# A change to a kernel

A Trainium2 kernel in Tile. Each change is traced through the code before it is run; then its result is given, and at the end why.

## The inputs

From the reference program:

~~~python
D_MODEL = 1024
BATCH = 1
SEQ = 512
DEPTH = 2
GRID_W = 64
CTX_LEN = 256
N_MIXERS = 3
Q_BLOCK = 128
ROPE_THETA = 10000.0
NORM_EPS = 1e-6
N_MOD = 6
MLA_HEADS = 8
MLA_Q_LORA = 512
MLA_KV_LORA = 256
MLA_NOPE = 128
MLA_ROPE = 64
MLA_V = 128
CONV_WIDTH = 3
CONV_DIM = D_MODEL
GQA_HEADS = 16
GQA_KV_HEADS = 8
GQA_HEAD_DIM = 128
MOE_GROUPS = 4
MOE_EXPERTS_PER_GROUP = 8
MOE_EXPERTS = MOE_GROUPS * MOE_EXPERTS_PER_GROUP
MOE_TOP_K = 2
MOE_FF = 512
MOE_BLOCK = 128
kernel_name = "hybrid_mla_conv_gqa_hier_moe_dit"
~~~

The reference program's inputs, by name, type and shape:

~~~text
x: float32 [1, 512, 1024]
c: float32 [1, 1024]
ctx: float32 [1, 256, 1024]
c_ctx: float32 [1024]
w_mod: float32 [2, 1024, 6144]
b_mod: float32 [2, 6144]
norm_mix_g: float32 [2, 1024]
norm_ffn_g: float32 [2, 1024]
mla_w_dq: float32 [1, 1024, 512]
mla_g_q: float32 [1, 512]
mla_w_uq: float32 [1, 512, 1536]
mla_w_dkv: float32 [1, 1024, 320]
mla_g_kv: float32 [1, 256]
mla_w_ukv: float32 [1, 256, 2048]
mla_w_o: float32 [1, 1024, 1024]
conv_w_in: float32 [1, 1024, 3072]
conv_w: float32 [1, 3, 1024]
conv_w_out: float32 [1, 1024, 1024]
gqa_w_qkv: float32 [0, 1024, 4096]
gqa_q_norm_g: float32 [0, 128]
gqa_k_norm_g: float32 [0, 128]
gqa_w_o: float32 [0, 2048, 1024]
moe_w_group: float32 [2, 1024, 4]
moe_b_group: float32 [2, 4]
moe_w_expert: float32 [2, 1024, 32]
moe_b_expert: float32 [2, 32]
moe_w_gate: float32 [2, 32, 1024, 512]
moe_w_up: float32 [2, 32, 1024, 512]
moe_w_down: float32 [2, 32, 512, 1024]
final_norm_g: float32 [1024]
~~~

## The kernel

This version passes the check below. Parts that the changes do not touch are left out, as marked.

~~~python
from contextlib import ExitStack
import numpy as np
import concourse.bass as bass
import concourse.tile as tile
from concourse import mybir
from concourse._compat import with_exitstack
F32 = mybir.dt.float32
F32R = mybir.dt.float32r
BF16 = mybir.dt.bfloat16
I32 = mybir.dt.int32
AF = mybir.ActivationFunctionType
ALU = mybir.AluOpType
AX = mybir.AxisListType.X
PSUM = bass.MemoryType.PSUM
P = 128
D = 1024
SEQ = 512
# ... lines 18 to 26 left out
EXPERTS = 32
GROUPS = 4
PER = 8
FF = 512
SLOTS = 64
# ... lines 32 to 34 left out
NTAB = 5
C_ID = 0
C_IOTA = C_ID + P
# ... lines 38 to 49 left out
def _constants():
# ... lines 51 to 62 left out
    for t in range(4):
        for a in range(2):
            at = t * 32 + a * half
            k[:, C_COST + at:C_COST + at + half] = cos[a, t * P:(t + 1) * P]
            k[:, C_SINT + at:C_SINT + at + half] = sin[a, t * P:(t + 1) * P]
# ... lines 68 to 74 left out
def backbone(ctx: ExitStack, tc: tile.TileContext, A, out):
    nc = tc.nc
    sync, act, dve, pool, pe = nc.sync, nc.scalar, nc.vector, nc.gpsimd, nc.tensor
    keep = ctx.enter_context(tc.tile_pool(name="keep", bufs=1))
# ... lines 79 to 87 left out
    def split(hi, lo, src, lo_engine=dve):
        act.copy(hi, src)
        lo_engine.tensor_sub(lo, src, hi.bitcast(F32))
# ... lines 91 to 103 left out
    for r in range(2):
        act.activation(cond[:, :, r], craw[:, r, :], AF.Silu)
# ... lines 106 to 124 left out
    ident = kc[:, C_ID:C_ID + P]
    iota = kc[:, C_IOTA:C_IOTA + SEQ]
# ... lines 127 to 133 left out
    R = keep.tile([P, 4, EXPERTS, NTAB], BF16, name="R")
    posm = keep.tile([P, 4, EXPERTS], F32, name="posm")
    novi = keep.tile([1, EXPERTS], I32, name="novi")
    wayi = keep.tile([1, EXPERTS], I32, name="wayi")
# ... lines 138 to 141 left out
    def mod_product(mps, mv, j, first, last):
        for i in range(4):
            pe.matmul(mps[32 * i:32 * i + 32, :], cond[:, j, :], mv[:, i // 2, i % 2],
                      start=first, stop=last, tile_position=(0, 32 * i))
    def mod_finish(psum, macc, l, g):
        nr = 2 if (l, g) == (0, 0) else 1
        tps = psum.tile([P, 4, P], F32, tag="s1", name=f"mtp{l}{g}")
        for q in range(4):
            pe.transpose(tps[:, q, :], macc[:, :, q], ident)
# ... lines 151 to 163 left out
    def mod_steps(psum, wacc, l, v, h, blk, by_pool):
# ... lines 165 to 169 left out
        def step(j):
            w, c = mv[j // 4][:, j % 4], lat[:, j:j + 1]
            if j == 0:
                act.activation(wacc, w, AF.Identity, scale=c)
            elif by_pool:
                if j % 2:
                    dve.tensor_scalar_mul(w, w, c)
                else:
                    act.activation(w, w, AF.Identity, scale=c)
# ... lines 179 to 181 left out
        def finish():
            ps = psum.tile([P, 8], F32, tag="s1", name=f"mps{l}{v}{h}")
            wv = wacc.rearrange("k (p j) -> k p j", j=8)
            hs = slice(64 * h, 64 * h + 64)
            for j in range(8):
                pe.matmul(ps[hs, j:j + 1], wv[:, :, j], ones[:, :1], start=True, stop=True, tile_position=(0, 64 * h))
# ... lines 188 to 191 left out
    def diag_rows(diag, col, engine=dve):
        engine.tensor_mul(diag.rearrange("k (p j) -> k p j", j=8),
                       ident.unsqueeze(2).to_broadcast([P, P, 8]),
# ... lines 195 to 208 left out
    def sq_sum(dst, src, width, junk):
        act.activation(junk[:, :width], src, AF.Square, accum_out=dst)
    def norms(srcs, junk):
# ... lines 212 to 217 left out
        def step(i):
            at = 10 * (i // 2) + i % 2
            sq_sum(nrm[:, at:at + 1], srcs[i], D, junk(i))
# ... lines 221 to 223 left out
    def keep_clock(psum, tag, n, name, after=None):
        ps = psum.tile([P, 512], F32, tag=tag, name=f"idle{name}")
        if after is not None:
            pe.matmul(ps[:, :P], ones, after, start=True, stop=True)
        for i in range(n):
            pe.matmul(ps, tri_b, tri_b.unsqueeze(1).to_broadcast([P, 4, P]), start=True, stop=True)
    def transposed(tp, src):
        v = src.rearrange("t (p j) -> t j p", j=8)
        for j in range(8):
            pe.transpose(tp[j // 4][:, j % 4, :], v[:, j, :], ident)
    STEPS = SEQ // SLOTS + 1
    gates = {(l, e, i): None for l in range(DEPTH) for e in range(EXPERTS) for i in range(4)}
    downs = {}
    def load_gates(l, n, big):
        e, h, w = n // 4, n % 4 // 2, ("moe_w_gate", "moe_w_up")[n % 2]
        if e < EXPERTS:
            b = (ozblk if n % 11 in (2, 3) else big)(f"gu{l}_{n}", F32).rearrange("p (j f) -> p j f", j=4)
            sync.dma_start(b, A[w][l, e].rearrange("(p j) f -> p j f", j=8)[:, 4 * h:4 * h + 4, :])
            gates[l, e, n % 4] = b
    def load_down(l, e):
        if e < EXPERTS:
            downs[l, e] = []
            for h in range(2):
                b = wblk(f"d{l}_{e}_{h}").rearrange("p (q f) -> p q f", q=2)
                sync.dma_start(b, A["moe_w_down"][l, e][256 * h:256 * h + 256].rearrange("(q p) f -> p q f", q=2))
                downs[l, e].append(b)
    def wo_half(w, nm, dh, rawblk, blk):
# ... lines 251 to 258 left out
        def make(kh, k):
# ... lines 260 to 262 left out
            s = slice(k * 512, (k + 1) * 512)
# ... lines 264 to 268 left out
    def out_projection(psum, sp, l, hi, lo, halves, x, big, within, per_tile, begun):
# ... lines 270 to 273 left out
        for dh in range(2):
            wh, wl = halves[dh]
            for t in range(4):
                ps, done = begun.get(n) or (psum.tile([P, 512], F32, tag="s1", name=f"op{l}{dh}{t}"), [])
                for k in range(len(done), 8):
                    s = slice(k % 4 * 512, (k % 4 + 1) * 512)
# ... lines 280 to 282 left out
                if n == len(begun) // 2:
                    for h in range(2):
                        gps = psum.tile([P, 512], F32, tag="s1", name=f"g1ps{l}{h}")
                        pe.matmul(gps, ones, diag[:, h * 512:(h + 1) * 512], start=True, stop=True)
                        act.copy(g1[:, h * 512:(h + 1) * 512], gps)
                    diag_rows(diag, mcol[:, l, 5, 0, :], pool)
                if n == 3:
                    gps = psum.tile([P, 512], F32, tag="s1", name=f"g2ps{l}")
                    for h in range(2):
                        pe.matmul(gps[64 * h:64 * h + 64, :], ones[:, :64], diag[:, h * 512:(h + 1) * 512],
                                  start=True, stop=True, tile_position=(0, 64 * h))
                    act.copy(diag[:, :512], gps)
# ... lines 295 to 304 left out
    def router_parts(psum, sp, l, x, big):
        NL = GROUPS + EXPERTS
# ... lines 307 to 318 left out
        tb = big(f"rtmp{l}")
        dve.memset(tb[:, :1], 0.0)
        fparts = [big(f"fp{l}{i}", BF16).rearrange("p (w f) -> p w f", w=4) for i in range(3)]
        def part(t, w):
            return (fparts[t][:, w] if t < 3 else fparts[w][:, 3]).rearrange("k (j p) -> k j p", j=8)
        def weights():
# ... lines 325 to 328 left out
            act.copy(dg[:NL, 0:1], ps[:NL, 0:1])
            dve.tensor_scalar_mul(dg[:NL], ident[:NL, :NL], dg[:NL, 0:1])
# ... lines 331 to 333 left out
        def shifts():
# ... lines 335 to 337 left out
            act.copy(shr, ps)
        def square(t):
            if t == 0:
                hold["xn"] = big(f"xn{l}").rearrange("p (b f) -> p b f", b=2)
                hold["fT"] = tb[:, D:].rearrange("p (j t) -> p j t", j=8)
# ... lines 343 to 347 left out
        def parts_of(t, w):
            v = hold["xn"][:, t % 2].rearrange("k (p j) -> k j p", j=8)
            act.copy(part(t, w), v)
            if w < 2:
                (dve if w and t < 2 else pool).tensor_sub(v, v, part(t, w))
# ... lines 353 to 355 left out
        def turned(t):
            tp, fT = hold[t], hold["fT"]
            act.copy(fT[:, :4], tp[0])
            dve.tensor_copy(fT[:, 4:], tp[1])
        def logits(t):
# ... lines 361 to 365 left out
            act.copy(lT[:NL], ps[:NL])
        def logits_turn(t):
            lT = hold["lT", t]
            pt = hold["pt", t] = psum.tile([P, NL], F32, tag="s1", name=f"lgt{l}{t}")
            pe.transpose(pt, lT[:NL], ident[:NL, :NL])
        def logits_out(t):
            dve.scalar_tensor_tensor(lg[:, t, :], hold["pt", t], hold["r", t], shr, op0=ALU.mult, op1=ALU.add)
        def exp_tables():
            act.activation(nrm[:, 31:], ones[:, :1], AF.Exp)
        def route():
            at = [0]
            def new(*shape):
                n = int(np.prod(shape))
                v = tb[:, at[0]:at[0] + n]
                at[0] += n
                if len(shape) == 2:
                    v = v.rearrange("p (a b) -> p a b", b=shape[1])
                elif len(shape) == 3:
# ... lines 384 to 406 left out
            keep_clock(psum, "s1", 18, f"a{l}")
            cmp = new(EXPERTS, STEPS)[:1]
            th, tw = new(STEPS)[:1], new(STEPS)[:1]
            dve.tensor_scalar(th, iota[:1, :STEPS], SLOTS / 2, SLOTS / 2, op0=ALU.mult, op1=ALU.add)
            dve.tensor_scalar(tw, iota[:1, :STEPS], float(SLOTS), -float(SLOTS), op0=ALU.mult, op1=ALU.add)
# ... lines 412 to 436 left out
            keep_clock(psum, "s1", 12, f"q{l}", q.rearrange("p a b -> p (a b)"))
            dve.tensor_reduce(k, q, axis=AX, op=ALU.min)
            dve.tensor_tensor(gh, ig, wide(gk, GROUPS), op=ALU.is_equal)
            dve.tensor_tensor(o[0], ie, wide(k, PER), op=ALU.is_equal)
# ... lines 441 to 446 left out
            dve.tensor_tensor(o[1], ie, wide(k, PER), op=ALU.is_equal)
            dve.tensor_add(q, o[0], o[1])
            asg = sp.tile([P, 4, EXPERTS], BF16, tag="asg", name=f"asg{l}")
            ghe = gh.unsqueeze(3).to_broadcast([P, 4, GROUPS, PER])
            dve.tensor_mul(asg.rearrange("p t (g e) -> p t g e", g=GROUPS), deep(q), ghe)
            pp = psum.tile([P, 4, EXPERTS], F32, tag="s1", name=f"pp{l}")
            for t in range(4):
                for u in range(t + 1):
                    pe.matmul(pp[:, t, :], tri_b if u == t else ones_b, asg[:, u, :], start=u == 0, stop=u == t)
            cp = psum.tile([1, EXPERTS], F32, tag="s1", name=f"cp{l}")
            for u in range(4):
                pe.matmul(cp, ones_b[:, :1], asg[:, u, :], start=u == 0, stop=u == 3)
            keep_clock(psum, "s1", 10, f"b{l}")
            dve.tensor_reduce(gk, gq, axis=AX, op=ALU.add)
            w = [new(4, GROUPS), new(4, GROUPS)]
            for i in range(2):
                dve.tensor_mul(q, ep, o[i])
                dve.tensor_reduce(w[i].rearrange("p t g -> p (t g)"), q, axis=AX, op=ALU.add)
            p1 = new(4, EXPERTS)
            dve.scalar_tensor_tensor(p1, pp, 1.0, asg, op0=ALU.add, op1=ALU.mult)
            dve.tensor_scalar_add(posm, p1, -1.0)
            cs = new(EXPERTS)[:1]
            act.copy(cs, cp)
            def rest():
                dve.tensor_tensor(cmp, cs.unsqueeze(2).to_broadcast([1, EXPERTS, STEPS]),
                                  th.unsqueeze(1).to_broadcast([1, EXPERTS, STEPS]), op=ALU.is_gt)
                dve.tensor_reduce(cs, cmp, axis=AX, op=ALU.add)
                dve.tensor_copy(novi, cs)
                dve.tensor_scalar_min(cs, cs, 4.0)
                dve.tensor_copy(wayi, cs)
                ws_ = new(4, GROUPS)
                dve.tensor_add(ws_, w[0], w[1])
                dve.reciprocal(ws_, ws_)
                dve.tensor_mul(ws_, ws_, gh)
                dve.tensor_mul(ws_, ws_, wide(gk, GROUPS))
                for i in range(2):
                    dve.tensor_mul(w[i], w[i], ws_)
                    dve.tensor_mul(o[i], o[i], wide(w[i].rearrange("p t g -> p (t g)"), PER))
                dve.tensor_add(q, o[0], o[1])
                left = q.rearrange("p (t g) e -> p t (g e)", g=GROUPS)
                for n in range(3):
                    dve.tensor_copy(R[:, :, :, 2 + n], left)
                    if n < 2:
                        dve.tensor_sub(left, left, R[:, :, :, 2 + n])
                act.activation(cs, cs, AF.Silu)
            return rest
        return square, root, scaled, parts_of, turn, turned, logits, logits_turn, logits_out, route, part, weights, shifts, exp_tables
    def moe(l, x, big, part, weights, gain, start, step, ahead=lambda i: None):
        with ExitStack() as st:
            psum = st.enter_context(tc.tile_pool(name=f"mps{l}", bufs=1, space=PSUM))
            mp = st.enter_context(tc.tile_pool(name=f"mp{l}", bufs=1))
            tA, tB = ozblk(f"mA{l}", F32), ozblk(f"mB{l}", F32)
# ... lines 499 to 505 stand in the diff
            tab = mp.tile([P, EXPERTS + 2, 2], F32, name=f"tab{l}")
            tabh = mp.tile([P, EXPERTS, 2], F32, name=f"tabh{l}")
            sel = mp.tile([P, 2], F32, name=f"sel{l}")
            NB = 2
            def onehot(pos, first, nb, tag):
                pt = mp.tile([P, 4, nb, SLOTS], BF16, tag=f"pt{nb}", bufs=nb, name=f"pt{l}_{tag}")
                dve.tensor_tensor(pt, pos.unsqueeze(3).to_broadcast([P, 4, nb, SLOTS]),
                                  iota[:, first:first + SLOTS].unsqueeze(1).unsqueeze(1).to_broadcast([P, 4, nb, SLOTS]),
                                  op=ALU.is_equal)
                return pt
            def table(pt, r, nb, c0, tag, n=SLOTS):
                tb = psum.tile([P, nb, NTAB], F32, tag="xt", name=f"tb{l}_{tag}")
                for i in range(nb):
                    for t in range(4):
                        for h in range(P // n):
                            pe.matmul(tb[n * h:n * h + n, i, :], pt[:, t, i, :n], r[:, t, i, :],
                                      start=t == 0, stop=t == 3, tile_position=(0, n * h))
                cc = slice(c0, c0 + nb)
# ... lines 524 to 570 stand in the diff
            def weighted(y, tw, onehots=True, lo_engine=pool):
                dve.scalar_tensor_tensor(ys, y, tw[:, 1:2], g2, op0=ALU.mult, op1=ALU.mult)
                y0, y1 = yst[:, 0], yst[:, 1]
                act.copy(y0[:64], ys[:64])
                act.copy(y1[64:], ys[64:])
# ... lines 576 to 582 stand in the diff
                    cps = psum.tile([P, 512], F32, tag="c", bufs=3, name=f"c{l}_{tag}_{n}")
                    pe.matmul(cps, ohs[:, t * P:(t + 1) * P], yst[:, h], start=True, stop=True)
                    xs = x[t][:, 512 * h:512 * h + 512]
                    dve.tensor_add(xs, xs, cps)
            def block(e, pos, first, tag):
                pt = onehot(pos, first, 1, tag)
                xr = psum.tile([P, 512], F32, tag="xt", name=f"xr{l}_{tag}")
                for t in range(4):
                    for w in range(3):
                        for h in range(2):
                            pe.matmul(xr[64 * h:64 * h + 64, :], pt[:, t, 0, :], part(t, w)[:, 4 * h:4 * h + 4, :],
                                      start=t == 0 and w == 0, stop=t == 3 and w == 2, tile_position=(0, 64 * h))
                act.copy(ys, xr)
                table(pt, R[:, :, e:e + 1, :], 1, EXPERTS, tag)
                tx = psum.tile([P, 4, 2, SLOTS], F32, tag="ht", name=f"tx{l}_{tag}")
                for j in range(4):
                    pe.transpose(tx[:, j], ys[:, j * P:(j + 1) * P], ident)
                for j in range(4):
                    for h in range(2):
                        k = 4 * h + j
                        act.activation(xTo[:, k, :], tx[:, j, h], AF.Identity,
                                       bias=mcol[:, l, 3, 0, k:k + 1], scale=mcol[:, l, 4, 0, k:k + 1])
                slo, hTo = ys[:, :256], ys[:, 256:]
                for q in range(2):
                    c = slice(q * P, (q + 1) * P)
                    gu = psum.tile([P, 2, P], F32, tag="o" if q == 0 else "c", bufs=1 if q == 0 else 3, name=f"gu{l}_{tag}{q}")
                    for j in range(8):
                        j = 4 * (j % 2) + j // 2
                        for s in range(2):
                            for h in range(2):
                                pe.matmul(gu[64 * h:64 * h + 64, s], xTo[:, j, :],
                                          gates[l, e, j // 4 * 2 + s][:, j % 4, 256 * h + q * P:256 * h + (q + 1) * P],
                                          start=j == 0 and s == 0, stop=j == 7 and s == 1, tile_position=(0, 64 * h))
                    act.activation(slo[:, c], gu[:, 0], AF.Silu)
                    dve.tensor_mul(slo[:, c], slo[:, c], gu[:, 1])
                y = psum.tile([P, 512], F32, tag="ht", name=f"y{l}_{tag}")
                dve.tensor_scalar(ohs, iota, tab[:, EXPERTS, 0:1], None, op0=ALU.is_equal)
                for q in range(2):
                    c = slice(q * P, (q + 1) * P)
                    tp = psum.tile([P, P], F32, tag="xt", name=f"htp{l}_{tag}{q}")
                    pe.transpose(tp, slo[:, c], ident)
                    act.copy(hTo[:, c], tp)
                    for k in (q, q + 2):
                        for h in range(2):
                            pe.matmul(y[64 * h:64 * h + 64, :], hTo[:, q * P + k // 2 * 64:q * P + k // 2 * 64 + 64],
                                      downs[l, e][k // 2][:, k % 2, 512 * h:512 * h + 512],
                                      start=k == 0, stop=k == 3, tile_position=(0, 64 * h))
                y0, y1 = yst[:, 0], yst[:, 1]
                cs = [slice(q * 256, (q + 1) * 256) for q in range(2)]
                for c in cs:
                    dve.scalar_tensor_tensor(ys[:, c], y[:, c], tab[:, EXPERTS, 1:2], g2[:, c], op0=ALU.mult, op1=ALU.mult)
                    act.copy(y0[:64, c], ys[:64, c])
                    act.copy(y1[64:, c], ys[64:, c])
                for c in cs:
                    dve.tensor_sub(y0[64:, c], ys[:64, c], y0[:64, c].bitcast(F32))
                    dve.tensor_sub(y1[:64, c], ys[64:, c], y1[64:, c].bitcast(F32))
                for q, c in enumerate(cs):
                    for t in range(4):
                        cps = psum.tile([P, 2, 256], F32, tag="c", bufs=3, name=f"c{l}_{tag}_{t}{q}")
                        for h in range(2):
                            pe.matmul(cps[:, h], ohs[:, t * P:(t + 1) * P], yst[:, h, c], start=True, stop=True)
                        xs = x[t].rearrange("k (h f) -> k h f", h=2)[:, :, c]
                        dve.tensor_add(xs, xs, cps)
# ... lines 646 to 653 stand in the diff
            def tables(b):
                es = slice(b * NB, (b + 1) * NB)
                pts[b] = onehot(posm[:, :, es], 0, NB, f"b{b}")
                def rest(n=0):
                    table(pts[b], R[:, :, es, :], NB, b * NB, f"b{b}n{n}")
                    for g in range(4):
                        dve.tensor_copy(tabh[32 * g:32 * g + 32, es], tab[64 * (g // 2):64 * (g // 2) + 32, es])
                return rest
            act.copy(g2, gain)
# ... lines 663 to 669 stand in the diff
            rest1 = tables(1)
            def ahead_of(e):
                b, j0 = e // NB + 1, 4 * (e % NB)
                if e == 0:
                    b, js, lists = 0, (range(4), range(4, 8)), range(1, 2)
                elif e == 1:
# ... lines 676 to 756 stand in the diff
            way = way_of(0)
            for e in range(EXPERTS):
                b = e // NB
# ... lines 760 to 778 stand in the diff
                weighted(y, sel, True, dve if e == EXPERTS - 1 else pool)
                if e == EXPERTS - 1:
                    start()
                    ahead(2)
                    for t in range(4):
                        combine((2 * t, 2 * t + 1), e)
                        if l == 0:
                            keep_clock(psum, "o", 2, f"c{l}{t}")
                        if t:
                            step(t - 1)
                    step(3)
                    if l == 0:
                        keep_clock(psum, "o", 8, f"d{l}")
                for n in range(4 * e + 11, 4 * e + 15):
                    load_gates(l, n, big)
                if e + 3 < EXPERTS - 1:
                    load_down(l, e + 3)
                elif e == EXPERTS - 3:
                    load_down(l, EXPERTS - 1)
                if EXPERTS - 3 <= e < EXPERTS - 1:
                    ahead(e - EXPERTS + 3)
    QW = NOPE + ROPE
    KW = KVL + ROPE
    scale = float(QW ** -0.5)
    class _PS:
        def __init__(self, singles, doubles=None):
            self.singles, self.doubles, self.n = list(singles), doubles, 0
        def tile(self, shape, dt, tag, name):
            if tag == "s2":
                return self.doubles.tile(shape, dt, tag=tag, name=name, bufs=1)
            at = self.n % sum(b for _, b in self.singles)
            self.n += 1
            for p, bufs in self.singles:
                if at < bufs:
                    return p.tile(shape, dt, tag=tag, name=name, bufs=bufs)
                at -= bufs
    st_ps, st_s2 = ExitStack(), ExitStack()
    singles = st_ps.enter_context(tc.tile_pool(name="ps0", bufs=1, space=PSUM))
    ps0 = _PS([(singles, 6)], st_s2.enter_context(tc.tile_pool(name="ps0d", bufs=1, space=PSUM)))
    ckT = [kv.tile([P, 2, NKEY], F32R, name=f"ckT{i}") for i in range(2)]
    kA = kv.tile([P, NKEY], F32R, name="kA")
    kB = kv.tile([P, NKEY], F32R, name="kB")
    kq = kv.tile([P, C_ALL - C_START], F32, name="kq")
    rq = kv.tile([P, 2, 4], F32, name="rq")
    cqT = [xblk(f"cqT{i}", F32R).rearrange("p (j t) -> p j t", j=4) for i in range(2)]
    raws, uq, ukv = {}, {}, {}
    def load_pair(hp):
        a, b = wblk(f"wu{hp}")[:, :8 * QW], wblk(f"wk{hp}")[:, :1024]
# ... lines 827 to 841 left out
    def split_kv(hp):
        b = raws[hp][1]
        kvS = wblk(f"kvS{hp}", F32R)
        for j in range(2):
            s = slice(j * 512, (j + 1) * 512)
            split(kvS[:, s], kvS[:, 1024 + j * 512:1024 + (j + 1) * 512], b[:, s], pool if hp else dve)
        ukv[hp] = kvS.rearrange("p (w j h s c) -> p w j h s c", w=2, j=2, h=2, s=2)
    with st_c:
# ... lines 850 to 880 left out
        dve.tensor_copy(R[:, :, :, 0], kc[:, C_PIDX:C_PIDX + 1].unsqueeze(1).to_broadcast([P, 4, EXPERTS]))
        dve.tensor_copy(R[:, :, :, 1], kc[:, C_TIDX:C_TIDX + 4].unsqueeze(2).to_broadcast([P, 4, EXPERTS]))
        xsrc = x0 + [cx[:, 0], cx[:, 1]]
        xss, xr, xtp = [], [], []
# ... lines 885 to 887 left out
        def x_root(i):
            xr.append(rstd_of(sp, xss[i], 1, D, f"xr{i}"))
        def x_turn(i):
            v = xsrc[i].rearrange("t (p j) -> t j p", j=8)
            xtp.append([ps0.tile([P, 4, P], F32, tag="s1", name=f"xtp{i}{h}") for h in range(2)])
            for j in range(8):
                pe.transpose(xtp[i][j // 4][:, j % 4, :], v[:, j, :], ident)
        def x_turned(i):
            for h, eng in ((0, act.copy), (1, dve.tensor_copy)):
                dst = xTl[:, :, i * P:(i + 1) * P] if i < 4 else xTc[:, :, (i - 4) * P:(i - 3) * P]
                eng(dst[:, 4 * h:4 * h + 4], xtp[i][h])
# ... lines 899 to 901 left out
        for i in range(6):
# ... lines 903 to 906 left out
            dve.tensor_scalar_mul(xsrc[i], xsrc[i], xr[i])
# ... lines 908 to 937 left out
        def ckv_mm(t, j):
            if t < 2:
                a, b = aHc[:, j, t * P:(t + 1) * P], aLc[:, j, t * P:(t + 1) * P]
            else:
                u = slice((t - 2) * P, (t - 1) * P)
# ... lines 943 to 946 left out
        def ckv_norm(ts_):
            ss = sp.tile([P, 2], F32, tag="ss2", bufs=2, name=f"ckss{ts_[0]}")
            for i, t in enumerate(ts_):
# ... lines 950 to 952 left out
            for i, t in enumerate(ts_):
# ... lines 954 to 956 left out
        def k_rope(t, o):
# ... lines 958 to 960 left out
            else:
                v = o[:, KVL:].rearrange("t (a h i) -> t a h i", a=2, h=2)
                at = (t - 2) * 32
                ct = ks[:, C_COST - C_KEEP + at:C_COST - C_KEEP + at + 32].rearrange("t (a i) -> t a i", a=2)
                sn = ks[:, C_SINT - C_KEEP + at:C_SINT - C_KEEP + at + 32].rearrange("t (a i) -> t a i", a=2)
# ... lines 966 to 974 left out
        def ckv_T(t):
            tp = ps0.tile([P, 2, 2 * P], F32, tag="s1", name=f"cktp{t}")
            for i in range(2):
                for j in range(2):
                    pe.transpose(tp[:, j, i * P:(i + 1) * P], ckn[t + i][:, j * P:(j + 1) * P], ident)
            ts_ = slice(t * P, (t + 2) * P)
            return ckT[0][:, :, ts_], ckT[1][:, :, ts_], tp
# ... lines 982 to 997 left out
        def cq_mm(m, j):
            ms = slice(m * P, (m + 1) * P)
# ... lines 1000 to 1002 left out
        def cq_evac(m):
            act.activation(cqT[0][:, m, :], cq[m], AF.Identity, scale=gq[:, m:m + 1])
# ... lines 1005 to 1031 left out
        for m in range(4):
# ... lines 1033 to 1037 left out
            elif m == 2:
# ... lines 1039 to 1042 left out
        for t in range(6):
            pe.transpose(kps[:, t * P:(t + 1) * P], kpe[:, t].rearrange("t c i -> t (c i)"), ident)
        act.copy(kA[:64], kps[:64, :NKEY])
        act.copy(kB[64:], kps[64:, :NKEY])
# ... lines 1047 to 1055 left out
    with tc.tile_pool(name="att", bufs=1) as sp:
# ... lines 1057 to 1060 left out
        small = posm.rearrange("p t e -> p (t e)")
# ... lines 1062 to 1066 left out
        def late(copy, rest):
            if copy is not None:
                lates[0].append(copy)
# ... lines 1070 to 1074 left out
        def q_nope(h):
# ... lines 1076 to 1080 left out
            late(lambda: act.copy(q[:, 0], ps), lambda: dve.tensor_sub(q[:, 1], ps, q[:, 0].bitcast(F32)))
        def q_rope(hp):
# ... lines 1083 to 1092 left out
            late(lambda: act.copy(rr[:, 0], ps), rest)
# ... lines 1094 to 1102 left out
        def q_planes(hp, rt):
            q = sp.tile([P, 3, SEQ], F32R, tag="qr", bufs=2, name=f"qr{hp}")
            act.copy(q[:64, 0], rt[:64])
            act.copy(q[64:, 1], rt[64:])
            act.copy(q[64:, 0], rt[:64])
            act.copy(q[:64, 1], rt[64:])
# ... lines 1109 to 1111 left out
        def values(hp, n):
# ... lines 1113 to 1116 left out
            ps = ps0.tile([P, 2, 2, P], F32, tag="s1", name=f"v{hp}_{n}")
            for i in range(2):
                tt = slice((2 * n + i) * P, (2 * n + i + 1) * P)
                for j in range(2):
                    mm3(ps[:, i], ckT[0][:, j, tt], ckT[1][:, j, tt], kvS[:, 0, j, :, 1, :], kvS[:, 1, j, :, 1, :], j == 0, j == 1)
            ns = slice(2 * n, 2 * n + 2)
            vs = [vS[2 * hp + h] for h in range(2)]
            def copies():
                for h in range(2):
                    act.copy(vs[h][:, 0, ns], ps[:, :, h])
            def rest():
                for h in range(2):
                    dve.tensor_sub(vs[h][:, 1, ns], ps[:, :, h], vs[h][:, 0, ns].bitcast(F32))
            late(copies, rest)
        def keys(h):
            kvS = ukv[h // 2]
            kT[h] = sp.tile([P, 2, NKEY], F32R, tag="kT", bufs=2, name=f"kT{h}")
            for lo_, hi_ in ((0, 512), (512, NKEY)):
# ... lines 1135 to 1139 left out
                late(lambda kh=kh, kps=kps: act.copy(kh, kps),
                     lambda kh=kh, kl=kl, kps=kps: dve.tensor_sub(kl, kps, kh.bitcast(F32)))
        cols = (slice(0, 512), slice(512, NKEY))
        prob, pT = {}, {}
        def scores(u):
            h, qt = u // 4, u % 4
            qs = slice(qt * P, (qt + 1) * P)
            hs = slice(64 * (h % 2), 64 * (h % 2) + 64)
# ... lines 1148 to 1153 left out
            for n, (lt, rt) in enumerate(ops):
# ... lines 1155 to 1172 left out
        def prob_T(u):
# ... lines 1174 to 1176 left out
            qq = slice(u % 2 * P, (u % 2 + 1) * P)
            out_ = []
            for k3 in range(2):
                tp = ps0.tile([P, 3, P], F32, tag="s1", name=f"ptp{u}{k3}")
                for k in range(3):
                    pe.transpose(tp[:, k, :], p[:, (3 * k3 + k) * P:(3 * k3 + k + 1) * P], ident)
                t = pT[u // 2][k3]
                out_.append((t[:, 0, :, qq], t[:, 1, :, qq], tp))
            return out_
        avs = {}
        def attend(f, part):
            h = f // 2
            if part == 0:
                avs[f] = ps0.tile([P, 256], F32, tag="s1", name=f"av{f}")
            av = avs[f]
            for k in range(3 * part, 3 * part + 3):
                t = pT[f][part]
                mm3(av, vS[h][:, 0, k, :], vS[h][:, 1, k, :], t[:, 0, k % 3, :], t[:, 1, k % 3, :], k == 0, k == 5)
            if part == 0:
# ... lines 1196 to 1198 left out
            hf = slice(f % 2 * 256, (f % 2 + 1) * 256)
# ... lines 1200 to 1228 left out
        def early(t, ks_):
# ... lines 1230 to 1232 left out
            for k in ks_:
                s = slice(k % 4 * 512, (k % 4 + 1) * 512)
# ... lines 1235 to 1237 left out
        waccs = (wacc, iota)
# ... lines 1239 to 1241 left out
        halves = [mod_steps(ps0, waccs[i % 2], *lv, i % 2, mod_blk(i), True)
                  for i, lv in enumerate((l, v) for l, v in [(0, v) for v in range(2, 6)] + [(1, v) for v in range(2)]
                                         for _ in range(2))]
# ... lines 1245 to 1294 left out
    ps0 = _PS([(singles, 6), (st_ps.enter_context(tc.tile_pool(name="psb", bufs=1, space=PSUM)), 2)])
    sync.dma_start(iota, A["consts"][:, C_IOTA:C_IOTA + SEQ])
# ... lines 1297 to 1299 left out
    def finish_mixer(psum, sp, l, hi, lo, w, first_half, x, second=None, begun={}):
# ... lines 1301 to 1303 left out
        _, steps1, h1, l1 = second
        (square, root, scaled, parts_of, turn, turned, logits, logits_turn, logits_out, route, part, weights,
# ... lines 1306 to 1359 left out
        return part, rest, gain
    with tc.tile_pool(name="sm0", bufs=1) as sp:
        part, rest, gain = finish_mixer(ps0, sp, 0, lambda k: oT[k // 2][:, 0, k % 2, :], lambda k: oT[k // 2][:, 1, k % 2, :],
# ... lines 1363 to 1384 left out
    moe(0, x1, big, part, rest, gain, start, step, ahead)
    with tc.tile_pool(name="ps1", bufs=1, space=PSUM) as psum_:
        ps1 = _PS([(psum_, 8)])
        with tc.tile_pool(name="sm1", bufs=1) as sp:
# ... lines 1389 to 1393 left out
            def scaling(i):
                nd[i] = sp.tile([P, P], F32, tag="nd", bufs=4, name=f"nd{i}")
                dve.tensor_scalar_mul(nd[i], ident, ry[i])
# ... lines 1397 to 1402 left out
            def turned(q):
                ts = slice(2 * q * P, (2 * q + 2) * P)
                for k in range(4):
                    for j in (2 * k, 2 * k + 1):
                        o, sc, sh = xT1[j // 4][:, j % 4, ts], mcol[:, 1, 1, 0, j:j + 1], mcol[:, 1, 0, 0, j:j + 1]
                        if k % 2 == 0:
                            act.activation(o, tps[q][k][:, j % 2, :], AF.Identity, bias=sh, scale=sc)
                        else:
                            dve.tensor_scalar(o, tps[q][k][:, j % 2, :], sc, sh, op0=ALU.mult, op1=ALU.add)
                    if k % 2:
                        for m in (k - 1, k):
                            js = slice(2 * m % 4, 2 * m % 4 + 2)
                            split(aH[m // 2][:, js, ts], aL[m // 2][:, js, ts], xT1[m // 2][:, js, ts], dve if m % 2 else pool)
# ... lines 1416 to 1433 left out
            for mm in range(8):
# ... lines 1435 to 1443 left out
                def product(s, j, ts=slice(0, SEQ)):
                    w = ws_parts[mm, s]
                    mm3(cps[s][:, ts], w[:, 0, j], w[:, 1, j], aH[j // 4][:, j % 4, ts], aL[j // 4][:, j % 4, ts],
                        j == 0, j == 7)
                if mm == 0:
                    for q in range(2):
                        for j in range(8):
                            for s in (1, 2, 0):
                                product(s, j, slice(2 * q * P, (2 * q + 2) * P))
# ... lines 1453 to 1471 left out
                act.copy(z, cps[1])
# ... lines 1473 to 1482 left out
        with tc.tile_pool(name="sm1b", bufs=1) as sp:
            part, rest, gain = finish_mixer(ps1, sp, 1, lambda k: zT[k // 2][:, 0, k % 2, :], lambda k: zT[k // 2][:, 1, k % 2, :],
# ... lines 1485 to 1496 left out
    moe(1, x1, big, part, rest, gain, begin, step_out)
    last()
    for t in range(4):
        o = ob[t // 2][:, t % 2]
        if t < 3:
            act.activation(o, o, AF.Identity, scale=ro[t])
# ... lines 1503 to 1509 left out
def kernel(**inputs):
# ... lines 1511 to 1521 left out
    outs = [nc.dram_tensor(f"out_{i}_dram", s, mybir.dt.from_np(np.dtype(d)), kind="ExternalOutput").ap()
            for i, (s, d) in enumerate(_OUTS)]
# ... lines 1524 to 1528 left out
~~~

## The check

Each version is built for the chip and then run in the instruction-level simulator with its race detector on. The run must end, and the outputs must be finite and agree with the reference within bounds. A version can fail by a data race, a semaphore race, a deadlock, NaN or inf, wrong values, a read of memory that it has not written, or a refusal by the build. The simulator fills memory that was never written with NaN and refuses most reads of bytes that still belong to an earlier tile. Tile gives a tile its slot at its first write; tiles of one tag take their slots in the order in which the code first writes them, while other ready work may be reordered; a deadlock over slots is found when the kernel is built.

## Change 1, to the kernel above

~~~diff
--- before.py
+++ after.py
@@ -499,7 +499,7 @@
             xTs = [tA[:, i * 1024:(i + 1) * 1024].rearrange("p (j s) -> p j s", j=8) for i in range(2)]
             yst = mp.tile([P, 2, 512], F32R, name=f"yst{l}")
             ohs = mp.tile([P, 512], F32R, name=f"ohs{l}")
-            sl, hT = tB[:, :256], tB[:, 256:512]
+            hT = tB[:, :256]
             g2 = tB[:, 512:1024]
             xTo = tB[:, 1024:1536].rearrange("p (j s) -> p j s", s=SLOTS)
             ys = tB[:, 1536:2048]
@@ -524,47 +524,49 @@
                 dve.tensor_reduce(tab[:, cc, 0], tb[:, :, 0:2], axis=AX, op=ALU.add)
                 dve.tensor_scalar_add(tab[:, cc, 0], tab[:, cc, 0], 4096.0)
                 dve.tensor_reduce(tab[:, cc, 1], tb[:, :, 2:5], axis=AX, op=ALU.add)
-            def fetch(pt, dst, js, tag, evac=True, bank="xt", lists=range(NB)):
+            def fetch(pt, dst, js, tag, bank="xt", lists=range(NB)):
                 ns = slice(lists[0] * SLOTS, (lists[-1] + 1) * SLOTS)
                 xt = psum.tile([P, len(js), ns.stop - ns.start], F32, tag=bank, name=f"xt{l}_{tag}_{js[0]}")
-                for t in range(4):
-                    for w in range(3):
-                        for j in js:
-                            pe.matmul(xt[:, j - js[0], :], part(t, w)[:, j, :], pt[:, t].rearrange("p i s -> p (i s)")[:, ns],
-                                      start=j == js[0] and t == 0 and w == 0, stop=j == js[-1] and t == 3 and w == 2)
+                def products(ts=range(4)):
+                    for t in ts:
+                        for w in range(3):
+                            for j in js:
+                                pe.matmul(xt[:, j - js[0], :], part(t, w)[:, j, :], pt[:, t].rearrange("p i s -> p (i s)")[:, ns],
+                                          start=j == js[0] and t == 0 and w == 0, stop=j == js[-1] and t == 3 and w == 2)
                 def out_():
                     for j in js:
                         act.activation(dst[:, j, ns], xt[:, j - js[0], :], AF.Identity,
                                        bias=mcol[:, l, 3, 0, j:j + 1], scale=mcol[:, l, 4, 0, j:j + 1])
-                if not evac:
-                    return out_
-                out_()
-            def gate_up(xT, e, n, gu, between, sl=sl):
-                c = FF * n // P
+                return products, out_
+            def gate_up(xT, e, n, gu, between):
+                c = FF * n // SLOTS
                 for j in range(8):
                     for s in range(2):
                         w = gates[l, e, j // 4 * 2 + s]
-                        for h in range(P // n):
-                            pe.matmul(gu[n * h:n * h + n, s, :], xT[:, j, :n], w[:, j % 4, c * h:c * h + c],
-                                      start=j == 0 and s == 0, stop=j == 7 and s == 1, tile_position=(0, n * h))
+                        for h in range(SLOTS // n):
+                            at = 64 * s + n * h
+                            pe.matmul(gu[at:at + n, :c], xT[:, j, :n], w[:, j % 4, c * h:c * h + c],
+                                      start=j == 0, stop=j == 7, tile_position=(0, at))
                     if j in between:
                         between[j]()
-                act.activation(sl[:, :c], gu[:, 0, :], AF.Silu)
-                dve.tensor_mul(sl[:, :c], sl[:, :c], gu[:, 1, :])
-            def h_T(n, tag, sl=sl, hT=hT):
-                c = FF * n // P
-                tp = psum.tile([P, 256], F32, tag="ht", name=f"htp{l}_{tag}")[:, :c]
-                for q in range(c // P):
-                    pe.transpose(tp[:, q * P:(q + 1) * P], sl[:, q * P:(q + 1) * P], ident)
-                act.copy(hT[:, :c], tp)
-            def down(e, n, y, hT=hT):
+                for i in range(2):
+                    cs = slice(i * c // 2, (i + 1) * c // 2)
+                    act.activation(ys[:64, cs], gu[:64, cs], AF.Silu)
+                    dve.tensor_mul(ys[:64, cs], ys[:64, cs], gu[64:, cs])
+            def h_T(n, tag):
+                nb = 4 * n // SLOTS
+                tp = psum.tile([P, 256], F32, tag="ht", name=f"htp{l}_{tag}")[:, :64 * nb]
+                for q in range(nb):
+                    pe.transpose(tp[:, q * 64:(q + 1) * 64], ys[:64, q * P:(q + 1) * P], ident[:64, :64])
+                act.copy(hT[:, :64 * nb], tp)
+            def down(e, n, y):
                 d = downs[l, e]
                 for i in range(2):
                     for k in ((i, i + 2) if n == SLOTS else (i,)):
                         for h in range(2):
                             for u in (range(1) if n == SLOTS else range(2)):
                                 at = 64 * h + n * u
-                                s = k % 2 * P + k // 2 * 64 if n == SLOTS else n * (2 * u + k)
+                                s = k * 64 if n == SLOTS else k * 64 + u * n
                                 r = k // 2 if n == SLOTS else u
                                 pe.matmul(y[at:at + n, :], hT[:, s:s + n], d[r][:, k % 2, 512 * h:512 * h + 512],
                                           start=k == 0, stop=k == (3 if n == SLOTS else 1), tile_position=(0, at))
@@ -576,7 +578,7 @@
                 if onehots:
                     dve.tensor_scalar(ohs, iota, tw[:, 0:1], None, op0=ALU.is_equal)
                 lo_engine.tensor_sub(y0[64:], ys[:64], y0[:64].bitcast(F32))
-                lo_engine.tensor_sub(y1[:64], ys[64:], y1[64:].bitcast(F32))
+                dve.tensor_sub(y1[:64], ys[64:], y1[64:].bitcast(F32))
             def combine(ns, tag):
                 for n in ns:
                     t, h = n // 2, n % 2
@@ -646,8 +648,8 @@
             def further(e):
                 nv = nc.values_load(novi[0:1, e:e + 1], min_val=0, max_val=STEPS)
                 po = mp.tile([P, 4, 1], F32, tag="po", name=f"po{l}_{e}")
-                dve.tensor_scalar_add(po, posm[:, :, e:e + 1], -float(2 * SLOTS))
-                with tc.For_i(4, nv, 1):
+                dve.tensor_scalar_add(po, posm[:, :, e:e + 1], -float(SLOTS))
+                with tc.For_i(3, nv, 1):
                     dve.tensor_scalar_add(po, po, -float(SLOTS))
                     block(e, po, 0, f"q{e}")
             pts = {}
@@ -663,7 +665,8 @@
             load_gates(l, 9, big)
             rest = tables(0)
             for h in range(2):
-                fetch(pts[0], xTs[0], range(4 * h, 4 * h + 4), "b0", bank="xt" if h else "o", lists=range(1))
+                for f in fetch(pts[0], xTs[0], range(4 * h, 4 * h + 4), "b0", bank="xt" if h else "o", lists=range(1)):
+                    f()
             weights()
             keep_clock(psum, "gu", 0, f"e{l}")
             load_gates(l, 10, big)
@@ -676,81 +679,62 @@
                     js, lists = (range(4), range(4, 8)), range(NB)
                 else:
                     js, lists = (range(j0, j0 + 4),), range(NB)
-                if b < EXPERTS // NB:
-                    for k, j in enumerate(js):
-                        fetch(pts[b], xTs[b % 2], j, f"b{b}", bank=("xt", "o")[k], lists=lists)
-            def expert(e, n, y):
+                if b == EXPERTS // NB:
+                    return (lambda: None,) * 2
+                for k, j in enumerate(js):
+                    products, out_ = fetch(pts[b], xTs[b % 2], j, f"b{b}", bank=("o", "xt")[k - len(js)], lists=lists)
+                    if k < len(js) - 1:
+                        products()
+                        out_()
+                products(range(3))
+                return lambda: products(range(3, 4)), out_
+            def expert(e, n, y, left):
                 b, i = e // NB, e % NB
                 between = {}
                 if e:
-                    between[5] = lambda: combine(range(3), f"{e - 1}n{n}")
-                gu = psum.tile([P, 2, 256], F32, tag="gu", name=f"gu{l}_{e}_{n}")[:, :, :FF * n // P]
+                    between[4] = lambda: combine(range(4, 6), f"{e - 1}n{n}")
+                gu = psum.tile([P, 512], F32, tag="gu", name=f"gu{l}_{e}_{n}")
                 gate_up(xTs[b % 2][:, :, SLOTS * i:SLOTS * i + SLOTS], e, n, gu, between)
                 dve.tensor_copy(sel, (tab if n == SLOTS else tabh)[:, e])
+                left()
                 if e:
-                    combine(range(3, 7), f"{e - 1}n{n}")
+                    combine(range(6, 8), f"{e - 1}n{n}")
                 else:
-                    keep_clock(psum, "o", 6, f"g{l}{n}")
+                    keep_clock(psum, "o", 3, f"g{l}{n}")
                 h_T(n, f"{e}n{n}")
-                if e:
-                    combine(range(7, 8), f"{e - 1}n{n}")
                 down(e, n, y)
-            def expert_more(e, y, blocks):
+            def expert_more(e, y, n, left, tag):
                 b, i = e // NB, e % NB
-                tag = f"{e}v{len(blocks)}{blocks[-1][1]}"
-                xos = (xTo, tB[:, :512].rearrange("p (j s) -> p j s", s=SLOTS))
-                slo, hTo = ys[:, :256], ys[:, 256:]
-                pto = {}
-                def start_block(k):
-                    pto[k] = onehot(posm[:, :, e:e + 1], blocks[k][0], 1, f"o{tag}{k}")
-                def fetch_block(k):
-                    n = blocks[k][1]
+                pto = onehot(posm[:, :, e:e + 1], SLOTS, 1, f"o{tag}")
+                def fetch_more():
                     for h, bank in enumerate(("o", "ht")):
-                        xt = psum.tile([P, 4, n], F32, tag=bank, name=f"xo{l}_{tag}{k}{h}")
+                        xt = psum.tile([P, 4, n], F32, tag=bank, name=f"xo{l}_{tag}{h}")
                         for t in range(4):
                             for w in range(3):
                                 for j in range(4):
-                                    pe.matmul(xt[:, j], part(t, w)[:, 4 * h + j, :], pto[k][:, t, 0, :n],
+                                    pe.matmul(xt[:, j], part(t, w)[:, 4 * h + j, :], pto[:, t, 0, :n],
                                               start=j == 0 and t == 0 and w == 0, stop=j == 3 and t == 3 and w == 2)
                         for j in range(4):
                             m = 4 * h + j
-                            act.activation(xos[k][:, m, :n], xt[:, j], AF.Identity,
+                            act.activation(xTo[:, m, :n], xt[:, j], AF.Identity,
                                            bias=mcol[:, l, 3, 0, m:m + 1], scale=mcol[:, l, 4, 0, m:m + 1])
-                    table(pto[k], R[:, :, e:e + 1, :], 1, EXPERTS + k, f"o{tag}{k}", n)
-                def gates_of(k, between, *out_):
-                    n = blocks[k][1] if k < len(blocks) else SLOTS
-                    x_ = xos[k] if k < len(blocks) else xTs[b % 2][:, :, SLOTS * i:SLOTS * i + SLOTS]
-                    gu = psum.tile([P, 2, 256], F32, tag=("gu", "o")[k % 2], name=f"gu{l}_{tag}{k}")[:, :, :FF * n // P]
-                    gate_up(x_, e, n, gu, between, *out_)
-                def end_of(k):
-                    n = blocks[k][1]
-                    def down_():
-                        dve.tensor_scalar(ohs, iota, tab[:, EXPERTS + k, 0:1], None, op0=ALU.is_equal)
-                        yo = psum.tile([P, 512], F32, tag="xt", name=f"yo{l}_{tag}{k}")
-                        down(e, n, yo, hTo)
-                        weighted(yo, tab[:, EXPERTS + k], False, dve)
-                    return {1: lambda: h_T(n, f"{tag}{k}", slo, hTo), 3: down_,
-                            6: lambda: combine(range(2), f"{tag}{k}")}
-                start_block(0)
-                fetch_block(0)
-                between = {}
-                if e:
-                    for m, ns in ((1, (0, 3)), (3, (3, 6)), (5, (6, 8))):
-                        between[m] = lambda ns=ns: combine(range(*ns), f"{e - 1}o{tag}")
-                for k in range(len(blocks)):
-                    if k + 1 < len(blocks):
-                        start_block(k + 1)
-                        between[4] = lambda k=k: fetch_block(k + 1)
-                    gates_of(k, between, slo)
-                    between = end_of(k)
-                    if k:
-                        combine(range(2, 5), f"{tag}{k - 1}")
-                        between[2] = lambda k=k: combine(range(5, 8), f"{tag}{k - 1}")
-                gates_of(len(blocks), between)
+                    table(pto, R[:, :, e:e + 1, :], 1, EXPERTS, f"o{tag}", n)
+                left()
+                fetch_more()
+                gu = psum.tile([P, 512], F32, tag="gu", name=f"guo{l}_{tag}")
+                gate_up(xTo, e, n, gu, {4: lambda: combine(range(4, 8), f"{e - 1}o{tag}")} if e else {})
+                def down_():
+                    dve.tensor_scalar(ohs, iota, tab[:, EXPERTS, 0:1], None, op0=ALU.is_equal)
+                    yo = psum.tile([P, 512], F32, tag="xt", name=f"yo{l}_{tag}")
+                    down(e, n, yo)
+                    weighted(yo, tab[:, EXPERTS], False, dve)
+                gu = psum.tile([P, 512], F32, tag="o", name=f"gu{l}_{tag}")
+                gate_up(xTs[b % 2][:, :, SLOTS * i:SLOTS * i + SLOTS], e, SLOTS, gu,
+                        {1: lambda: h_T(n, f"{tag}"), 3: down_, 6: lambda: combine(range(2), f"{tag}")})
                 dve.tensor_copy(sel, tab[:, e])
-                combine(range(2, 5), f"{tag}{len(blocks) - 1}")
+                combine(range(2, 5), f"{tag}")
                 h_T(SLOTS, f"{tag}p")
-                combine(range(5, 8), f"{tag}{len(blocks) - 1}")
+                combine(range(5, 8), f"{tag}")
                 down(e, SLOTS, y)
             def way_of(e):
                 return nc.values_load(wayi[0:1, e:e + 1], min_val=0, max_val=4)
@@ -760,19 +744,22 @@
                 tc.switch_hint({g: way for g in mybir.ALL_ENGINES}, 5, f"way{l}_{e}")
                 if e == 0:
                     rest()
-                ahead_of(e)
+                left, out_ = ahead_of(e)
+                if e:
+                    combine(range(4), f"{e - 1}")
                 y = psum.tile([P, 512], F32, tag="y", name=f"y{l}_{e}")
                 after = tables(b + 2) if e % 2 and b + 2 < EXPERTS // NB else lambda: None
+                if e + 1 < EXPERTS:
+                    next_way = way_of(e + 1)
                 for arm in tc.Switch(way, 5, hint=f"way{l}_{e}"):
                     if arm < 2:
-                        expert(e, (SLOTS // 2, SLOTS)[arm], y)
-                    elif arm < 4:
-                        expert_more(e, y, ((SLOTS, (SLOTS // 2, SLOTS)[arm - 2]),))
+                        expert(e, (SLOTS // 2, SLOTS)[arm], y, left)
                     else:
-                        expert_more(e, y, ((2 * SLOTS, SLOTS), (SLOTS, SLOTS)))
+                        expert_more(e, y, SLOTS // 2 if arm == 2 else SLOTS, left, f"{e}v{arm}")
+                    if arm == 4:
                         further(e)
-                if e + 1 < EXPERTS:
-                    way = way_of(e + 1)
+                way = next_way
+                out_()
                 if e == 0:
                     rest1()
                 after()
~~~

### Trace

1. The diff in order.
 - Setup: `sl` goes; `hT = tB[:, :256]`.
 - `fetch`: `evac` goes; it returns `products, out_`, so the matmuls and the evacuation of tile `xt` are separate calls.
 - `gate_up`, `h_T`, `down`: gate on PSUM rows 0-63, up on rows 64-127 of one [P,512] bank; the hidden values go to `ys[:64]`; `hT` is in 64-column groups.
 - `weighted`: the second low-part subtraction goes to dve.
 - `further`: offset -SLOTS, loop from 3.
 - First fetch: both returned functions are called at once.
 - `ahead_of`: the last fetch stops after `products(range(3))`; its last trip and `out_` are returned. Bank index `("o", "xt")[k - len(js)]`.
 - `expert`, `expert_more`: call `left()`; one extra block instead of up to two; tags "o", "ht", "xt", "gu".
 - Main loop: `combine(range(4), ...)` before the Switch, `way_of(e + 1)` before it, `out_()` after it.

2. `tB` space. `hT` is columns 0-255, `g2` 512-1023, `xTo` 1024-1535, `ys` 1536-2047. Columns 256-511 are now unused, and the removed second half of `xos` (`tB[:, :512]`) no longer overlaps `hT`. No clash.

3. Are the shapes right for n=64? c = 512*64//64 = 512 and h is 0 only; at = 0 for gate and 64 for up. `gu[0:64, :512]` fills one bank of 512 fp32. Each s has its own start at j=0, on quadrants 0-1 or 2-3; the Trainium skill's PSUM page makes the zero region bank × written quadrants, so neither start clears the other's bits. `h_T`: nb=4, tp is [P,256], and column group q holds hidden rows 128q..128q+127. `down` reads s=k*64 against `d[k // 2][:, k % 2]`, hidden rows 256*(k//2)+128*(k%2) = 128k. They match.

4. For n=32: c=256, h is 0 or 1, at = 64s+32h. Rows 0-31 hold hidden 0-255 and rows 32-63 hold 256-511. `h_T`: nb=2, and group q has columns 64q+32u for half u. `down` reads s=k*64+32u with r=u, hidden 256u+128k. They match. Rows 0-63 are fully written before the transpose reads `ys[:64, q * P:(q + 1) * P]` for q<2, columns 0-255, which the two Silu/mul halves of 128 columns wrote.

5. Is `dve.tensor_mul(ys[:64, cs], ys[:64, cs], gu[64:, cs])` legal? One input is in SBUF and one in PSUM, so the limit of one PSUM tensor input holds. The different-quadrant hang concerns two SBUF inputs; there is only one here. It closes.

6. Does `ys` get overwritten too early in `expert_more`? The second `gate_up` runs h_T at j=1, `down_` at j=3 (which writes `ys` through `weighted`), and combine at j=6; its own Silu into `ys` comes after j=7 in code order. The readers of `ys` (two act copies, two subtractions) come earlier, and Tile orders the later write behind them. It closes.

7. `yst` and `ohs` for e-1. Code order is combine 0-3 before the Switch, then 4-5 at j=4 and 6-7 after `left()` in `expert`; in `expert_more`, 4-7 at j=4 of the first gate_up. All eight come before `down_` rewrites `ohs` and `yst`. Within `expert_more` the new parts are 0-1, 2-4, 5-7: all eight again.

8. Loop counts. Arm 4 now covers 64+64 tokens; `po` starts at posm-64, and the first trip subtracts 64 more, giving 128 as the first uncovered position. Before, it was -128 then -64, giving 192 after three blocks, with the loop from 4. One fewer block pairs with a start one lower, consistent with 64-token thresholds above 128. The lines that finish `th` are left out, but both versions read the same `novi`, and the shift of one is consistent.

9. `next_way` is loaded while `way` is live. At e=31 no load occurs and `way = next_way` repeats an old value that nothing uses. e=0 defines it first. No unbound name.

10. PSUM tags of `moe`: "xt", "o", "ht", "gu", "y" at bufs=1 and "c" at bufs=3, eight banks. Which bank does the fetch left open use? For e=0, js has two entries: k=0 gives index -2, "o"; k=1 gives index -1, "xt". For e≥2, js has one entry: index -1, "xt". So the unfinished tile is always in "xt". `products(range(3))` writes it before the Switch, which takes the tag's only slot.

11. Who finishes that tile? `left()` inside each arm issues the t=3 matmuls. The only readers are the activations in `out_()`, and the loop has `way = next_way` then `out_()` after the whole Switch. So the tile cannot be released until after the Switch ends.

12. Does an arm need "xt" meanwhile? Arms 0 and 1: `expert` uses "c", "gu", "ht", "y" and at e=0 "o" from keep_clock. The k=0 tile in "o" was evacuated before by `products(); out_()`. These arms close.

13. Arms 2 to 4: after `left()`, `fetch_more()` takes "o" and "ht", then `table(pto, R[:, :, e:e + 1, :], 1, EXPERTS, f"o{tag}", n)`, whose first line is `tb = psum.tile([P, nb, NTAB], F32, tag="xt", ...)`. Its first matmul needs the "xt" slot. The pool is `bufs=1`, and this call gives no larger count. Later `yo` takes "xt" too, and in arm 4 `block` takes it for `xr`, for its table and for `tp`.

14. Could the open tile be released before `tb`? A tile's release depends on all its accessors, and the activations of `out_()` are accessors after the Switch. The Switch's contents cannot be interleaved with outside instructions, so `out_()` cannot move in front of `tb`. `tb` waits for the release, the release waits for `out_()`, and `out_()` waits for the Switch that contains `tb`. This is a cycle.

15. Does it depend on data? All five arms are traced and built for every e, so arm 2 at e=0 already meets it, whatever the routing. Only e=30 and 31 (b=15, next b=16 = EXPERTS//NB) return empty functions and escape. In the old version `fetch` called its `out_()` immediately (`evac=True`), so "xt" was free before the Switch.

16. Remaining spots: `y` has its own tag and is first written in the arms; `gu` in tag "o" of `expert_more` follows the evacuated fetch_more tile. `after()` takes "xt" after `out_()`, and `rest()` at e=0 takes it before `ahead_of`. No second fault.

17. Weighing: the arithmetic, row layout and combine order hold. The one fault is certain on every schedule: the "xt" tile is held open across the Switch while arms 2-4 ask for the same single slot. The forecast is a deadlock over slots, met when the kernel is built, first at e=0 in arm 2.

Verdict before the run: it deadlocks (chance of passing: 5 in 100).

### Result

The version deadlocked.

~~~text
DeadlockException: Deadlock detected!
Tile tb0_o0v2_4456 (needed by I-4457, InstMatmult from kernel.py::521) is waiting for a slot of tag 'xt' of pool 'mps0' (bufs=1); all of that tag's slots are held by xt0_b0_4_4165.
If the tiles on a line above must be live at the same time, raise bufs= for their tag or give some of them another tag.
  line 1511, in kernel: with tile.TileContext(nc) as tc:
~~~

## Trying a fix

Steps 13 and 14 found this fault. The message's `xt0_b0_4` is the fetch left open at e=0; `tb0_o0v2` is arm 2's `table` tile, waiting for the single slot of `xt`. Holding the open tile in one of tag `c`'s three slots frees `xt` for every arm.

~~~diff
--- before.py
+++ after.py
@@ -527,5 +527,6 @@
             def fetch(pt, dst, js, tag, bank="xt", lists=range(NB)):
                 ns = slice(lists[0] * SLOTS, (lists[-1] + 1) * SLOTS)
-                xt = psum.tile([P, len(js), ns.stop - ns.start], F32, tag=bank, name=f"xt{l}_{tag}_{js[0]}")
+                xt = psum.tile([P, len(js), ns.stop - ns.start], F32, tag=bank, bufs=3 if bank == "c" else 1,
+                               name=f"xt{l}_{tag}_{js[0]}")
                 def products(ts=range(4)):
                     for t in ts:
@@ -683,5 +684,5 @@
                     return (lambda: None,) * 2
                 for k, j in enumerate(js):
-                    products, out_ = fetch(pts[b], xTs[b % 2], j, f"b{b}", bank=("o", "xt")[k - len(js)], lists=lists)
+                    products, out_ = fetch(pts[b], xTs[b % 2], j, f"b{b}", bank=("o", "c")[k - len(js)], lists=lists)
                     if k < len(js) - 1:
                         products()
~~~

The open tile holds one `c` slot until `out_()`; `combine` and `block` keep two, and each of their `c` tiles is released by its own reader without a later `c` tile. The fetch needs at most 4 x 128 fp32, one bank, so the total stays at eight banks. `tb`, `yo` and `block` find `xt` free. What remains is slot handling across the Switch and its loop, or a value fault that the deadlock hid; success is likely. Chance of passing: 85 in 100.

The patched version deadlocked.

~~~text
DeadlockException: Deadlock detected!
Tile gu0_q01_5177 (needed by I-5076, BassTileLoopBlock from kernel.py::653) is waiting for a slot of tag 'c' of pool 'mps0' (bufs=3); only 1 of that tag's slots is held (by xt0_b0_4_4165), but this control-flow block can't start until as many are free as its body uses.
If the tiles on a line above must be live at the same time, raise bufs= for their tag or give some of them another tag.
  line 1512, in kernel: with tile.TileContext(nc) as tc:
~~~

### A second try, on top of the first

The first fault is gone: no tile waits for `xt` now. The first patch fell short at arm 4's loop. The message names I-5076, the loop block, and `gu0_q01`, its `c` tile. Here the loop block starts only when as many slots of `c` are free as its body uses. `block` writes one `gu` and eight `cps` tiles in `c`, so its body uses all three slots, while `xt0_b0_4` holds one until `out_()`, after the Switch. The open fetch can therefore go to a tag that no arm and no loop body uses. A repair returns it to `xt` and moves the arms' short-lived users of `xt`, namely `tb` and `yo` in `expert_more` and `xr`, `tb` and `tp` in `block`, to `c`. Nothing is then held in `c` from outside across the loop. `tables` keeps `xt`, since its `rest` runs outside the Switch.

~~~diff
--- before.py
+++ after.py
@@ -514,6 +514,6 @@
                                   op=ALU.is_equal)
                 return pt
-            def table(pt, r, nb, c0, tag, n=SLOTS):
-                tb = psum.tile([P, nb, NTAB], F32, tag="xt", name=f"tb{l}_{tag}")
+            def table(pt, r, nb, c0, tag, n=SLOTS, bank="xt"):
+                tb = psum.tile([P, nb, NTAB], F32, tag=bank, bufs=3 if bank == "c" else 1, name=f"tb{l}_{tag}")
                 for i in range(nb):
                     for t in range(4):
@@ -527,6 +527,5 @@
             def fetch(pt, dst, js, tag, bank="xt", lists=range(NB)):
                 ns = slice(lists[0] * SLOTS, (lists[-1] + 1) * SLOTS)
-                xt = psum.tile([P, len(js), ns.stop - ns.start], F32, tag=bank, bufs=3 if bank == "c" else 1,
-                               name=f"xt{l}_{tag}_{js[0]}")
+                xt = psum.tile([P, len(js), ns.stop - ns.start], F32, tag=bank, name=f"xt{l}_{tag}_{js[0]}")
                 def products(ts=range(4)):
                     for t in ts:
@@ -590,5 +589,5 @@
             def block(e, pos, first, tag):
                 pt = onehot(pos, first, 1, tag)
-                xr = psum.tile([P, 512], F32, tag="xt", name=f"xr{l}_{tag}")
+                xr = psum.tile([P, 512], F32, tag="c", bufs=3, name=f"xr{l}_{tag}")
                 for t in range(4):
                     for w in range(3):
@@ -597,5 +596,5 @@
                                       start=t == 0 and w == 0, stop=t == 3 and w == 2, tile_position=(0, 64 * h))
                 act.copy(ys, xr)
-                table(pt, R[:, :, e:e + 1, :], 1, EXPERTS, tag)
+                table(pt, R[:, :, e:e + 1, :], 1, EXPERTS, tag, bank="c")
                 tx = psum.tile([P, 4, 2, SLOTS], F32, tag="ht", name=f"tx{l}_{tag}")
                 for j in range(4):
@@ -623,5 +622,5 @@
                 for q in range(2):
                     c = slice(q * P, (q + 1) * P)
-                    tp = psum.tile([P, P], F32, tag="xt", name=f"htp{l}_{tag}{q}")
+                    tp = psum.tile([P, P], F32, tag="c", bufs=3, name=f"htp{l}_{tag}{q}")
                     pe.transpose(tp, slo[:, c], ident)
                     act.copy(hTo[:, c], tp)
@@ -684,5 +683,5 @@
                     return (lambda: None,) * 2
                 for k, j in enumerate(js):
-                    products, out_ = fetch(pts[b], xTs[b % 2], j, f"b{b}", bank=("o", "c")[k - len(js)], lists=lists)
+                    products, out_ = fetch(pts[b], xTs[b % 2], j, f"b{b}", bank=("o", "xt")[k - len(js)], lists=lists)
                     if k < len(js) - 1:
                         products()
@@ -720,5 +719,5 @@
                             act.activation(xTo[:, m, :n], xt[:, j], AF.Identity,
                                            bias=mcol[:, l, 3, 0, m:m + 1], scale=mcol[:, l, 4, 0, m:m + 1])
-                    table(pto, R[:, :, e:e + 1, :], 1, EXPERTS, f"o{tag}", n)
+                    table(pto, R[:, :, e:e + 1, :], 1, EXPERTS, f"o{tag}", n, "c")
                 left()
                 fetch_more()
@@ -727,5 +726,5 @@
                 def down_():
                     dve.tensor_scalar(ohs, iota, tab[:, EXPERTS, 0:1], None, op0=ALU.is_equal)
-                    yo = psum.tile([P, 512], F32, tag="xt", name=f"yo{l}_{tag}")
+                    yo = psum.tile([P, 512], F32, tag="c", bufs=3, name=f"yo{l}_{tag}")
                     down(e, n, yo)
                     weighted(yo, tab[:, EXPERTS], False, dve)
~~~

The loop body now uses `c`, `o` and `ht` only, all released before the loop starts, while `xt` and `y` stay held outside it. Each moved tile is at most one bank and is freed by its own copy, reduction or `weighted`, without any later `c` tile, so three slots suffice and the pool stays at eight banks. What remains is a value or ordering fault in the new row layout that both deadlocks hid; the trace's steps 3 and 4 speak against it. Chance of passing: 87 in 100.

The patched version passed the check.

The run confirms that the slot waits are gone and the outputs agree; the patched version was not run on a chip. The patch cures the fault and keeps the fetch open; `tb`, `yo`, `xr` and `tp` now share `c`'s slots with `combine`. No hunk was tested alone. The first forecast's "keep two" was not enough for the loop. "no arm" asks too much of a tag with spare slots. "`c`, `o` and `ht` only" omits the SBUF tag `pt1`.

## Why change 1 failed

The rule that decides is the message's own: a tile waits while all slots of its tag are held. Before the change, `fetch` evacuated its tile at once, so no tile of tag `xt` was held over the Switch. The second message, met by the first try's patch, adds a rule for loops: a loop block whose tiles of a tag are all first written in its body starts only when as many slots of that tag are free as its body uses. A tile held in one of several slots can therefore block a loop whose own tiles are all short-lived.

On a chip. The build stops while the instructions are being ordered, so no program exists and nothing reaches a chip.

The trace in hindsight. The forecast was right. Steps 10 to 14 decided it, and the message prints their pair of tiles. Step 17's place, e=0 in arm 2, matches `o0v2`. Step 8 rests partly on the left-out lines that finish `th`, and step 14 applies to the Switch a non-interleaving rule given for conditional blocks. The failing run settles that cycle and says nothing of the arithmetic of steps 3, 4 and 8; the patched version keeps those lines and passed. The loop's body used all of `c`'s slots before that too, but a `c` tile was held open across the loop only with the first try's patch, so the trace had no occasion to meet that wait.

To carry over. When a tile's fill and evacuation are split around a Switch, list every tile of the same tag first written inside each arm: with bufs=1, any such request waits on an evacuation placed after the Switch. With more slots, also count those that the tiles first written in a loop inside an arm use, since, where the loop uses no tile of that tag from outside, they must all be free before the loop starts.
